# A change to a kernel

A Trainium2 kernel in Tile. Each change is traced through the code before it is run; then its result is given, and at the end why.

## The inputs

From the reference program:

~~~python
D_MODEL = 1024
BATCH = 1
SEQ = 256
DEPTH = 1
MOBA_HEADS = 8
MOBA_HEAD_DIM = 64
MOBA_WIDTH = MOBA_HEADS * MOBA_HEAD_DIM
MOBA_ROT_DIM = MOBA_HEAD_DIM // 4
MOBA_BLOCK = 256
MOBA_TOPK = 3
MOBA_Q_CHUNK = 128
MLA_HEADS = 8
MLA_NOPE = 64
MLA_ROPE = 32
MLA_V = 64
MLA_Q_LORA = 384
MLA_KV_LORA = 256
MLA_WIDTH = MLA_HEADS * MLA_V
MLA_Q_BLOCK = 128
ROPE_THETA = 500000.0
D_FF = 4 * D_MODEL
EPS = 1e-6
IN_WIDTH = 3 * MOBA_WIDTH + MLA_Q_LORA + MLA_KV_LORA + MLA_ROPE + 2 * D_MODEL
D_MIX = D_MODEL
D_A = D_MIX // 2
D_B = D_MIX - D_A
A_GROUPS = 8
A_GROUP_DIM = D_A // A_GROUPS
CHUNK = 128
B_HEADS = 8
HEAD_DIM = D_B // B_HEADS
DILATED_BRANCHES = ((128, 1), (512, 4), (2048, 16))
ROPE_THETA_2 = 10000.0
D_IN = 2 * D_A + 3 * D_B
N_KEYS = 128
N_EXPERTS = N_KEYS * N_KEYS
PEER_HEADS = 8
PEER_TOPK = 16
D_KEY = 256
PEER_TOKEN_BLOCK = 128
_drawn_inputs = setup_inputs
def setup_inputs(seed=0):
    out = dict(first_inputs(seed))
    for name, value in second_inputs(seed + 1).items():
        if name != "x":
            out[name + "_2"] = value
    return out
def setup_inputs(seed=0):
    import zlib
    import numpy as np
    out = dict(_drawn_inputs(seed))
    spreads = {}
    factors = {'b_gate': 8.0,
     'norm1_g_2': 3.334,
     'ln_v_g_2': 18.437,
     'ln_v_b_2': 17.411,
     'b_spatial_2': 18.636,
     'out_norm_a_g_2': 20.526,
     'out_norm_b_g_2': 18.256,
     'norm2_g_2': 14.881,
     'final_norm_g_2': 8.361}
    for name, (base, spread) in spreads.items():
        noise = np.random.default_rng([zlib.crc32(name.encode()), seed]).standard_normal(out[name].shape)
        drawn = base * np.exp(spread * noise) if base else spread * noise
        out[name] = __import__('jax').numpy.asarray(drawn.astype(out[name].dtype))
    for name, factor in factors.items():
        out[name] = (out[name] * factor).astype(out[name].dtype)
    return out
~~~

## The kernel

This version passes the check below. Parts that the changes do not touch are left out, as marked.

~~~python
from contextlib import ExitStack
import numpy as np
import concourse.bass as bass
import concourse.tile as tile
from concourse import mybir
from concourse._compat import with_exitstack
F32 = mybir.dt.float32
F32R = mybir.dt.float32r
I32 = mybir.dt.int32
U32 = mybir.dt.uint32
AF = mybir.ActivationFunctionType
OP = mybir.AluOpType
AX = mybir.AxisListType
PSUM = bass.MemoryType.PSUM
DRAM = bass.MemoryType.DRAM
P = 128
S = 256
TB = 2
D = 1024
KB = 8
EPS = 1e-6
NEG = -1.0e30
# ... lines 23 to 39 stand in the diff
def constants():
    c = np.zeros((P, C_N), np.float32)
    q = np.arange(P)[:, None]
    k = np.arange(P)[None, :]
    c[:, C_CAUS + 128:C_CAUS + 256] = np.where(k <= q, 0.0, NEG)
    for tb in range(TB):
        i = tb * P + np.arange(P)[:, None]
        j = np.arange(S)[None, :]
        n = (np.abs(i - j) <= 64).astype(np.float64) + ((i - j) % 4 == 0) + ((i - j) % 16 == 0)
        c[:, C_DIL + tb * S:C_DIL + (tb + 1) * S] = np.where(n > 0, 8.0 * np.log(np.maximum(n, 1.0)), NEG)
    inv = np.float32(1.0) / (np.float32(10000.0) ** (np.arange(0, 64, 2, dtype=np.float32) / np.float32(64)))
    for tb in range(TB):
        ang = (tb * P + np.arange(P, dtype=np.float32))[:, None] * inv[None, :]
        c[:, C_R2 + tb * 64:C_R2 + tb * 64 + 32] = np.cos(ang)
        c[:, C_R2 + tb * 64 + 32:C_R2 + tb * 64 + 64] = np.sin(ang)
    for o, r in ((0, 16), (8, 32)):
# ... lines 56 to 63 stand in the diff
    nc = tc.nc
    vec, act, pe, pool = nc.vector, nc.scalar, nc.tensor, nc.gpsimd
    const = ctx.enter_context(tc.tile_pool(name="const", bufs=1))
    ring = ctx.enter_context(tc.tile_pool(name="ring", bufs=1))
    small = ctx.enter_context(tc.tile_pool(name="small", bufs=4))
    hp = ctx.enter_context(tc.tile_pool(name="hp", bufs=1))
# ... lines 70 to 103 stand in the diff
    def after(first, second):
        tc.add_manual_dep(second.ins, first.ins.name, mybir.DependencyInfo(
            mybir.DependencyClass.NoSync, mybir.DependencyReason.DATA), reason="issue order")
    line = [True, None]
    late = []
    def matmul(p, x, y, start, stop):
        in_line(pe.matmul(p, x, y, start=start, stop=stop))
    def in_line(i):
        if line[0]:
            if line[1] is not None:
                after(line[1], i)
            line[1] = i
    def turn(out, src):
        in_line(pe.transpose(out, src, ident))
    def defer(n, f):
        late.append([n, f])
    def tick(n=1):
        for e in late:
            e[0] -= n
        due = [e for e in late if e[0] <= 0]
        late[:] = [e for e in late if e[0] > 0]
        for e in reversed(due):
            e[1]()
    def settle():
        while late:
            tick(100)
    def mm3(p, xh, xl, yh, yl, first, last):
        matmul(p, xh, yh, first, False)
# ... lines 132 to 135 left out
    def split(p, h, l):
        turned_[0] = act.activation(h, p, AF.Copy)
        vec.tensor_tensor(l, p, h.bitcast(F32), op=OP.subtract)
    def acc(shape):
        return ps.tile(shape, F32, name="acc", bufs=4)
    def mid(shape):
        return ps.tile(shape, F32, name="mid", bufs=2)
    def tps(shape):
        return ps.tile(shape, F32, name="tps", bufs=2)
    def rsqrt(s0, s1=0.0):
        x, x2, y, t, z = (small.tile([P, 1], F32, name=f"rs_{n}") for n in ("x", "x2", "y", "t", "z"))
        c = 0.375 * 0.375
        vec.tensor_scalar(x, s0, EPS, s1, op0=OP.add, op1=OP.add)
        vec.tensor_scalar(y.bitcast(I32), x.bitcast(I32), -0.5, float(0x5F3759DF), op0=OP.mult, op1=OP.add)
        vec.tensor_scalar(t, y, x, y, op0=OP.mult, op1=OP.mult)
        vec.tensor_scalar(t, t, -10.0 / 3.0, t, op0=OP.add, op1=OP.mult)
        vec.tensor_scalar(y, t, 5.0, y, op0=OP.add, op1=OP.mult)
        vec.tensor_scalar(x2, x, c, None, op0=OP.mult)
        vec.tensor_scalar(t, y, x2, y, op0=OP.mult, op1=OP.mult)
        vec.tensor_scalar(z, y, c, None, op0=OP.mult)
        vec.tensor_scalar(t, t, -10.0 / 3.0, t, op0=OP.add, op1=OP.mult)
        vec.tensor_scalar(z, t, 5.0, z, op0=OP.add, op1=OP.mult)
        return z
    def rstd(srcs, junk, n):
        s = small.tile([P, 2], F32, name="ssq")
        for i, src in enumerate(srcs):
            squared[0] = act.activation(junk[:, i * 512:i * 512 + src.shape[1]], src, AF.Square, scale=float(n) ** -0.5,
                                        accum_out=s[:, i:i + 1])
        return rsqrt(s[:, 0:1], s[:, 1:2] if len(srcs) > 1 else 0.0)
    def parts(pl=hp):
        return (pl.tile([P, TB, KB, P], F32R, name="hh"), pl.tile([P, TB, KB, P], F32R, name="hl"))
    def gain_row(pl, name, n, tag="gain", queue=pool):
        g = pl.tile([P, n], F32, name=tag, bufs=2 if tag == "gain" else 1)
        ap = a[name]
        queue.dma_start(out=g[:, :n], in_=bass.AP(tensor=ap.tensor, offset=ap.offset, ap=[[0, P], [1, n]]))
        return g[:, :n]
    def transpose_split(src, nk, dsth, dstl):
        for k0 in range(0, nk, 4):
            n = min(4, nk - k0)
            p = tps([P, 4, P])
            for k in range(n):
                turn(p[:, k, :], src[:, (k0 + k) * P:(k0 + k + 1) * P])
            split(p[:, :n, :], dsth[:, k0:k0 + n, :], dstl[:, k0:k0 + n, :])
    def norm_parts(wk, src, n, gain, dsth, dstl, wait):
        y = xp.tile([P, D], F32, name="ny", bufs=2)
        r = rstd([src[:, c:min(c + 512, n)] for c in range(0, n, 512)], y, n)
        for c in range(0, n, 512):
            e = min(c + 512, n)
            vec.scalar_tensor_tensor(y[:, c:e], src[:, c:e], r, gain[:, c:e], op0=OP.mult, op1=OP.mult)
        defer(wait, lambda: transpose_split(y[:, :n], n // P, dsth, dstl))
    def residual(wk, x, pp, gain):
        y = xp.tile([P, D], F32, name="ny", bufs=2)
        r = rstd(pp, y, D)
        for b in range(2):
            c = slice(b * 512, (b + 1) * 512)
            vec.scalar_tensor_tensor(y[:, c], pp[b], r, gain[:, c], op0=OP.mult, op1=OP.mult)
            vec.tensor_tensor(x[:, c], x[:, c], y[:, c], op=OP.add)
    def project(*args, **kw):
        for _ in projecting(*args, **kw):
            pass
    def projecting(xh, xl, nk, blocks, step=1, behind=(None, None)):
        got = []
        for i, (name, u0, units, w, emit, *engines) in enumerate(blocks):
            ws = []
            for n, pieces in enumerate(units):
                for (h, l), c in zip(weights(name, u0 + n, pieces, engines, behind[i]), pieces):
                    ws += [(h[:, j:j + w], l[:, j:j + w]) for j in range(0, c, w)]
            got.append((ws, w, emit))
        for tb in range(TB):
            for ws, w, emit in got:
                p = acc([P, 512])
# ... lines 207 to 213 left out
    def rows_product(xh, xl, name, done):
        ws = [w for u in range(4) for w in weights(name, u)]
        for tb in range(TB):
# ... lines 217 to 222 left out
            done(tb, pp)
    def station(*args):
        for _ in stations(*args):
            pass
    def stations(name, u, xh, xl, tile_, done, behind=None):
        w = weights(name, u, behind=behind)
        p = tile_([P, 2, S])
        for n in range(2):
            for k in range(KB):
                h, l = (y[:, k * P:(k + 1) * P] for y in w[n])
                mm3(p[:, n, :], h, l, xh[:, :, k, :], xl[:, :, k, :], k == 0, k == KB - 1)
                if n == 1 and k == KB - 1:
                    tick()
                    done(u, p)
                if k % 4 == 3:
                    yield
    def rope(dst, src, cos, sin, nh, half, wk):
        c = cos.unsqueeze(1).to_broadcast([P, nh, half])
        s = sin.unsqueeze(1).to_broadcast([P, nh, half])
        x1, x2 = src[:, :, :half], src[:, :, half:]
        for d, y1, y2, op in ((dst[:, :, :half], x1, x2, OP.subtract), (dst[:, :, half:], x2, x1, OP.add)):
            t = wk.tile([P, 2, 8, 32], F32, name="rope_t", bufs=2)
            ta, tb_ = t[:, 0, :nh, :half], t[:, 1, :nh, :half]
            vec.tensor_tensor(ta, y1, c, op=OP.mult)
            vec.tensor_tensor(tb_, y2, s, op=OP.mult)
            vec.tensor_tensor(d, ta, tb_, op=op)
    def attention(wk, heads, masks, causal, filler, ahead, at):
        keys = [P if causal and tb == 0 else S for tb in range(TB)]
        cols = [slice(tb * keys[0], tb * keys[0] + keys[tb]) for tb in range(TB)]
        blocks = [(0, 0), (0, 1), (1, 1)] if causal else [(0, 0), (0, 1), (1, 0), (1, 1)]
        sm = {}
        def scores_(i):
            q, k, v, scale, done = heads[i]
            p = mid([P, 512])
# ... lines 257 to 259 left out
            for tb in range(TB):
                matmul(p[:, cols[tb]], q[:, tb, :], k[:, :keys[tb] // P, :], True, True)
            for tb in range(TB):
                vec.tensor_tensor_reduce(s[:, cols[tb]], p[:, cols[tb]], masks[tb], 1.0, LOW, op0=OP.add, op1=OP.max,
                                         accum_out=m[:, tb:tb + 1])
            vec.tensor_scalar(m, m, -scale, None, op0=OP.mult)
            for tb in range(TB):
                act.activation(s[:, cols[tb]], s[:, cols[tb]], AF.Exp, bias=m[:, tb:tb + 1], scale=scale,
                               accum_out=r[:, tb:tb + 1])
            vec.reciprocal(r, r)
            for tb in range(TB):
                vec.tensor_scalar(s[:, cols[tb]], s[:, cols[tb]], r[:, tb:tb + 1], None, op0=OP.mult)
        def turned(i):
            s = sm[i]
            t = tps([P, 4, P])
            for n, (kt, tb) in enumerate(blocks):
                c = cols[tb].start + kt * P
                turn(t[:, n, :], s[:, c:c + P])
            sm[i] = wk.tile([P, 4, P], F32, name="at_t", bufs=3)
            act.activation(sm[i][:, :len(blocks), :], t[:, :len(blocks), :], AF.Copy)
        def values(i):
            p = acc([P, S])
            pair_ = [(p[64 * n:64 * n + 64], heads[i + n][2], sm.pop(i + n)) for n in range(2)]
# ... lines 283 to 290 left out
        for n, _ in enumerate(ahead):
            if n in at:
                scores_(at.index(n))
        for i in range(len(heads)):
            next(filler, None)
# ... lines 296 to 298 left out
            next(filler, None)
            if i % 2:
                values(i - 1)
        for _ in filler:
            pass
    def head(qT, kT, v, h, scale, done):
        return (qT(h), kT(h), lambda kt: v[:, kt, h * 64:(h + 1) * 64], scale, lambda p: done(h // 2, p))
    def heads_T(src, nblk, width, dst):
        def f():
            p = tps([P, 4, P])
            for b in range(nblk):
                turn(p[:width, b, :], src[:, b * width:(b + 1) * width])
            act.activation(dst[:width], p[:width, :nblk, :], AF.Copy)
# ... lines 312 to 314 left out
    def gelu(dst, p, wk):
        c = 0.044715
        y = wk.tile([P, 512], F32, name="at_s", bufs=3)
        x = wk.tile([P, 4, P], F32, name="at_t", bufs=3).rearrange("p a b -> p (a b)")
        act.activation(y, p, AF.Square)
        act.activation(x, p, AF.Copy, scale=0.5)
        vec.scalar_tensor_tensor(y, y, 1.0 / c, x, op0=OP.add, op1=OP.mult)
        act.activation(y, y, AF.Tanh, scale=float(2.0 * c * np.sqrt(2.0 / np.pi)))
# ... lines 323 to 335 stand in the diff
    b1b = ExitStack()
    wkb = b1b.enter_context(tc.tile_pool(name="wk1b", bufs=1, side="right"))
    hh, hl = parts()
    for tb in range(TB):
        norm_parts(wk, x[tb], D, g_pre, hh[:, tb], hl[:, tb], 1 + tb)
    tick()
# ... lines 342 to 352 left out
    def cnat(p):
        c = wk.tile([P, 512], F32, name="cnat", bufs=2)
        if p is not None:
            copied[0] = act.activation(c[:, :p.shape[1]], p, AF.Copy)
# ... lines 357 to 364 left out
    def emit_rot(dst):
        def emit(tb, p):
# ... lines 367 to 369 left out
            heads_T(c, 4, P, dst[:, tb])
        return emit
    def emit_va(tb, p):
        act.activation(va[:, tb, :], p, AF.Copy)
# ... lines 374 to 380 left out
    def emit_ukv(b):
        def emit(tb, p):
            pv = p.rearrange("p (h d) -> p h d", h=4)
            c = cnat(None)
            cv = c[:, :384].rearrange("p (h d) -> p h d", h=4)
            act.activation(cv[:, :, :64], pv[:, :, :64], AF.Copy)
            vec.tensor_copy(cv[:, :, 64:], krr[tb].to_broadcast([P, 4, 32]))
            vec.tensor_copy(vb[:, tb, b * 256:(b + 1) * 256].rearrange("p (h d) -> p h d", h=4), pv[:, :, 64:])
            heads_T(c[:, :384], 4, 96, kbT[:, tb, 4 * b:4 * b + 4, :])
        return emit
    whole = [(1024, 1024)] * 2
    project(hh, hl, KB, [(f"w_in_n{W1_BLOCKS[0][0]}", 0, [(768, 768)] * 2, 384, emit_cq)])
    cst = xp.tile([P, C_I50], F32, name="cst")
# ... lines 394 to 399 stand in the diff
    pool.dma_start(out=bgate, in_=a["b_gate"])
    posf = const.tile([P, TB], F32, name="posf")
    vec.tensor_copy(posf, post)
    rsin = const.tile([P, TB, 24], F32, name="rsin")
    rcos = const.tile([P, TB, 24], F32, name="rcos")
    ang = const.tile([P, TB, 24], F32, name="ang")
    trn = const.tile([P, TB, 24], F32, name="trn")
    hpi = const.tile([P, 1], F32, name="hpi")
    vec.memset(hpi, float(np.pi / 2))
    for tb in range(TB):
        vec.tensor_scalar(ang[:, tb, :], cst[:, C_FREQ:C_FREQ + 24], posf[:, tb:tb + 1], None, op0=OP.mult)
    vec.tensor_scalar(trn, ang, float(1.0 / (2.0 * np.pi)), 12582912.0, op0=OP.mult, op1=OP.add)
    vec.tensor_scalar(trn, trn, -12582912.0, None, op0=OP.add)
    rest = 2.0 * np.pi
    for bits in (8, 9, 9, 24):
        e = 2.0 ** (np.floor(np.log2(abs(rest))) - bits + 1)
        c = float(np.float32(np.round(rest / e) * e))
        rest -= c
        vec.scalar_tensor_tensor(ang, trn, -c, ang, op0=OP.mult, op1=OP.add)
# ... lines 419 to 422 left out
    vec.tensor_scalar(bgate, bgate, 0.5, None, op0=OP.mult)
# ... lines 424 to 429 left out
    def latent(b):
        yield from projecting(ckh, ckl, 2, [("w_ukv", b, [(1024,)], 512, emit_ukv(b))])
        yield from projecting(cqh, cql, 3, [("w_uq", b, [(768, 384)], 384, emit_uq(b))])
    for _ in latent(0):
        pass
# ... lines 435 to 439 left out
    gates = wkb.tile([P, 16, S], F32, name="gates")
    def out_parts(oh, ol):
        def done(n, p):
            split(p.rearrange("p (b t) -> p b t", b=TB), oh[:, :, n, :], ol[:, :, n, :])
        return done
# ... lines 445 to 447 left out
    def gating():
        for u in range(8):
            yield from stations("w_gate", u, hh, hl, acc, gate_done, copied[0] if u else None)
    def whole_head(t):
        return lambda h: t[:96, :, h, :]
    attention(wk, [head(pair(qaT), pair(kaT), va, h, 0.125, out_parts(oah, oal)) for h in range(8)]
              + [head(whole_head(qbT), whole_head(kbT), vb, h, 96.0 ** -0.5, out_parts(obh, obl)) for h in range(8)],
              caus, True, gating(), latent(1), (5, 7))
# ... lines 456 to 462 stand in the diff
        for n in range(2):
            n8 = 2 * u + n
            pp = [acc([P, S]) for _ in range(2)]
            for p, oh, ol, base in ((pp[0], oah, oal, 0), (pp[1], obh, obl, 4)):
                for k in range(4):
                    h, l = (w[:, (base + k) * P:(base + k + 1) * P] for w in ws[n])
                    mm3(p, h, l, oh[:, :, k, :], ol[:, :, k, :], k == 0, k == 3)
            ma = wkb.tile([P, S], F32, name="ma", bufs=2)
            mb = wkb.tile([P, S], F32, name="mb", bufs=2)
            vec.scalar_tensor_tensor(ma, gates[:, n8, :], 1.0, pp[0], op0=OP.add, op1=OP.mult)
            vec.scalar_tensor_tensor(mb, gates[:, 8 + n8, :], 1.0, pp[1], op0=OP.add, op1=OP.mult)
            vec.tensor_tensor(ma, ma, mb, op=OP.add)
            mv = ma.rearrange("p (b t) -> p b t", b=TB)
            act.activation(mh[:, :, n8, :], mv, AF.Copy, scale=0.5)
            vec.scalar_tensor_tensor(ml[:, :, n8, :], mv, 0.5, mh[:, :, n8, :].bitcast(F32), op0=OP.mult, op1=OP.subtract)
    b1b.close()
    b1b = ExitStack()
    wk = b1b.enter_context(tc.tile_pool(name="wkm", bufs=1, side="right", reuse_waits="tile"))
    hh, hl = parts(wk)
    gpm = gain_row(wk, "g_post_mix", D)
    gpr = gain_row(wk, "g_pre_mlp", D)
    def mixed(tb, pp):
# ... lines 485 to 501 stand in the diff
        act.activation(r, p, AF.Relu)
        vec.tensor_tensor(r, r, r, op=OP.mult)
        mf[u] = (wk.tile([P, 2, S], F32R, name="mfh", bufs=5), wk.tile([P, 2, S], F32R, name="mfl", bufs=5))
        split(r, *mf[u])
    def down(us, pp, done=None):
        ws = {u: weights("w_down", u, behind=squared[0]) for u in us}
        for tt in ([[0], [1]] if len(us) > 1 else [[0, 1]]):
            for u in us:
                for n in range(2):
                    for tb in tt:
                        t = slice(tb * P, (tb + 1) * P)
                        for b in range(2):
                            c = slice(b * 512, (b + 1) * 512)
# ... lines 515 to 517 left out
            if done:
                done(tt[0], pp[tt[0]])
# ... lines 520 to 523 left out
    def up_first(b):
        mf[2 * b], mf[2 * b + 1] = ([wk.tile([P, 2, S], F32R, name=n, bufs=5) for n in ("mfh", "mfl")] for _ in range(2))
        def emit(tb, p):
            t = slice(tb * P, (tb + 1) * P)
            r = wk.tile([P, 2, S], F32, name="mr", bufs=3).rearrange("p a b -> p (a b)")
            act.activation(r, p, AF.Relu)
            vec.tensor_tensor(r, r, r, op=OP.mult)
            def f():
                q = tps([P, 4, P])
                for k in range(4):
                    turn(q[:, k, :], r[:, k * P:(k + 1) * P])
# ... lines 535 to 537 left out
        return emit
    project(hh, hl, KB, [("w_up_n", 2 * b, whole, 512, up_first(b)) + (pool,pool,vec)*b for b in range(2)],
            behind=(None, turned_[0]))
    pp = None
    LAST = 4
# ... lines 543 to 556 stand in the diff
    b2 = ExitStack()
    wk = b2.enter_context(tc.tile_pool(name="wk2", bufs=1, side="right", reuse_waits="tile"))
    qT = wk.tile([P, TB, 4, P], F32, name="qT")
    kT = wk.tile([P, TB, 4, P], F32, name="kT")
    vd = wk.tile([P, TB, 512], F32, name="vd")
# ... lines 562 to 576 left out
    gn2 = gain_row(xp, "norm2_g", D)
    def emit_rot2(dst):
        def emit(tb, p):
# ... lines 580 to 583 left out
            heads_T(c, 4, P, dst[:, tb])
        return emit
    def emit_vd(tb, p):
        act.activation(vd[:, tb, :], p, AF.Copy)
    def emit_ua(tb, p):
        gelu(ua[:, tb, :], p, wk)
    def emit_v(tb, p):
# ... lines 591 to 597 left out
        vec.tensor_scalar(c, c, mv[:, 0:1], r, op0=OP.subtract, op1=OP.mult)
        pool.tensor_tensor(c, c, lng, op=OP.mult)
        pool.tensor_tensor(vn[:, tb, :], c, lnb, op=OP.add)
    mxh, mxl = parts(wk)
    xnh, xnl = parts()
# ... lines 603 to 605 left out
    sq = wk.tile([P, 4, S], F32, name="mix_sq")
    def dilated(n, p):
        act.activation(sq[:, n, :], p, AF.Square)
        pv = p.rearrange("p (b t) -> p b t", b=TB)
        h, l = mxh[:, :, 4 + n, :], mxl[:, :, 4 + n, :]
        act.activation(h, pv, AF.Copy, scale=ong_t[:, n:n + 1])
        vec.scalar_tensor_tensor(l, pv, ong_t[:, n:n + 1], h.bitcast(F32), op0=OP.mult, op1=OP.subtract)
    def gated():
        for u, emit in ((2, emit_v), (0, emit_ua)):
            yield from projecting(hh, hl, KB, [("w_in_2", u, whole, 512, emit)], 2)
    attention(wk, [head(pair(qT), pair(kT), vd, h, 0.125, dilated) for h in range(8)],
              [cst[:, C_DIL + tb * S:C_DIL + (tb + 1) * S] for tb in range(TB)], False, gated(),
              projecting(hh, hl, KB, [("w_in_2", 8, whole, 512, emit_vd)]), (9, 12))
    ws = {2 * u + n: w for u in (2, 3, 0, 1) for n, w in enumerate(weights("w_out_2", u))}
    def mixed_half(tb, first, r):
        for b in range(2):
            c = slice(b * 512, (b + 1) * 512)
            p = acc([P, 512])
            for k in range(first, first + 4):
                mm3(p, mxh[:, tb, k, :], mxl[:, tb, k, :], ws[k][0][:, c], ws[k][1][:, c], k == first, k == first + 3)
            yield lambda p=p, c=c: vec.scalar_tensor_tensor(x[tb][:, c], p, r[tb], x[tb][:, c], op0=OP.mult, op1=OP.add)
    gp = []
    for g0 in (0, 4):
        p = acc([P, 4, TB, 64])
# ... lines 630 to 632 left out
        gp.append(p)
    p = tps([P, TB, 2])
    for tb in range(TB):
        for n in range(4):
            matmul(p[:, tb, :], sq[:, n, tb * P:(tb + 1) * P], ones2, n == 0, n == 3)
    vec.tensor_scalar(ssq[:, 1, :], p[:, :, 0], 1.0 / 512.0, None, op0=OP.mult)
    ys = []
    for tb in range(TB):
        o = wk.tile([P, 512], F32, name="cnat", bufs=2)
        for p, g0 in zip(gp, (0, 4)):
            vec.tensor_tensor(o[:, g0 * 64:(g0 + 4) * 64].rearrange("p (g c) -> p g c", g=4), p[:, :, tb, :],
                              bsp[:, g0:g0 + 4].unsqueeze(2).to_broadcast([P, 4, 64]), op=OP.add)
        vec.tensor_tensor(o, o, ua[:, tb, :], op=OP.mult)
        y = xp.tile([P, D], F32, name="ny", bufs=2)
        act.activation(y[:, 512:], o, AF.Square, scale=512.0 ** -0.5, accum_out=ssq[:, 0, tb:tb + 1])
        vec.tensor_tensor(y[:, :512], o, ong, op=OP.mult)
        ys.append(y)
    rb = [rsqrt(ssq[:, 1, tb:tb + 1]) for tb in range(TB)]
    ra = [rsqrt(ssq[:, 0, tb:tb + 1]) for tb in range(TB)]
    for tb in range(TB):
        added = list(mixed_half(tb, 4, rb))
# ... lines 654 to 657 left out
    for tb in range(TB):
        for f in mixed_half(tb, 0, ra):
            f()
        tick()
        act.dma_start(out=xres[:, tb, :], in_=x[tb])
# ... lines 663 to 672 stand in the diff
            after(turns[0], i)
    def best16(vals, idx, src, n, first=False):
        w = pq.tile([P, P], F32, name="tk_w", bufs=2)
        i = vec.max(vals[:, 0:8], src)
        if first:
            turn_of(i)
        vec.max_index(idx[:, 0:8], vals[:, 0:8], src)
# ... lines 680 to 703 stand in the diff
        def emit(tb, p):
            y = pq.tile([P, 512], F32, name="qn", bufs=1)
            act.activation(y, p, AF.Copy)
            def f():
                t = tps([P, 4, P])
                for k in range(4):
                    turn(t[:, k, :], y[:, k * P:(k + 1) * P])
                q = pq.tile([P, 4, P], F32, name="q", bufs=2)
                act.activation(q, t, AF.Copy)
                defer(1, lambda: scores([(2 * b, tb), (2 * b + 1, tb)], lambda i, n: q[:, 2 * i + n, :]))
            defer(1, f)
        return emit
    def query_done(u, p):
# ... lines 717 to 839 stand in the diff
        last = len(us) > 1
        for blocks in ([[(0, 0), (0, 1)], [(1, 0)], [(1, 1)]] if last else [[(tb, b) for tb in range(TB) for b in range(2)]]):
            for u in us:
                for n in range(2):
                    for tb, b in blocks:
                        t = slice(tb * P, (tb + 1) * P)
                        c = slice(b * 512, (b + 1) * 512)
                        mm3(po[tb][b], wt[u][0][:, n, t], wt[u][1][:, n, t], ws[u][n][0][:, c], ws[u][n][1][:, c],
                            u + n == 0, u == NU - 1 and n == 1)
# ... lines 849 to 855 left out
    def finish(tb, b):
        c = slice(b * 512, (b + 1) * 512)
# ... lines 858 to 860 left out
        vec.tensor_tensor(y[:, tb, c], y[:, tb, c], po[tb][b], op=OP.add)
        act.activation(z[:, 0, c], y[:, tb, c], AF.Square, scale=float(D) ** -0.5, accum_out=s[:, b:b + 1])
        pool.tensor_tensor(y[:, tb, c], y[:, tb, c], gfin[:, c], op=OP.mult)
# ... lines 864 to 866 left out
        act.activation(y[:, tb, :512], y[:, tb, :512], AF.Copy, scale=r)
        act.dma_start(out=out[tb * P:(tb + 1) * P, :512], in_=y[:, tb, :512])
        vec.tensor_scalar(y[:, tb, 512:], y[:, tb, 512:], r, None, op0=OP.mult)
        nc.sync.dma_start(out=out[tb * P:(tb + 1) * P, 512:], in_=y[:, tb, 512:])
    pool.dma_start(out=y, in_=xres)
    ap = a["final_norm_g"]
# ... lines 873 to 881 stand in the diff
    us = []
    for n0, n in blocks:
        for g in range(0, k, group):
            us.append(r[g:g + group, :, n0:n0 + n].transpose(1, 0, 2).reshape(P, group * n))
    return np.ascontiguousarray(np.stack(us))
def _station(w):
    k, n = w.shape[0] // P, w.shape[1] // (2 * P)
    return np.ascontiguousarray(w.reshape(k, P, n, 2, P).transpose(2, 1, 3, 0, 4).reshape(n, P, 2 * k * P))
def _rows(w):
    k = w.shape[0] // (2 * P)
    return np.ascontiguousarray(w.reshape(k, 2, P, w.shape[1]).transpose(0, 2, 1, 3).reshape(k, P, -1))
def layout(i):
    i = {k: np.asarray(v) for k, v in i.items()}
    a = {"consts": constants(), "ident": np.eye(P, dtype=np.float32)}
    a["x"] = i["x"].reshape(TB, P, D)
    a["positions"] = np.ascontiguousarray(i["positions"].reshape(TB, P).T)
    a["b_gate"] = np.ascontiguousarray(i["b_gate"].reshape(16, P).T)
    a["b_spatial"] = np.ascontiguousarray(i["b_spatial_2"][0].T)
    a["sub_keys"] = np.ascontiguousarray(i["sub_keys_2"][0].transpose(2, 0, 1))
    a["w_spatial"] = np.ascontiguousarray(i["w_spatial_2"][0].transpose(2, 0, 1))
# ... lines 902 to 906 left out
    a["out_norm_gt"] = np.ascontiguousarray(i["out_norm_b_g_2"].reshape(4, P).T)
    w = i["w_in"][0]
    for n0, n in W1_BLOCKS:
        a[f"w_in_n{n0}"] = _cols(w, [(n0, n)], 4)
# ... lines 911 to 913 left out
    a["w_branch"] = _station(np.concatenate([i["w_branch_a"][0], i["w_branch_b"][0]], axis=0))
# ... lines 915 to 922 left out
    u = i["expert_u_2"][0].reshape(NCHUNK // 2, 2, P, KB, P)
    a["expert_u"] = np.ascontiguousarray(u.transpose(0, 4, 1, 3, 2).reshape(NCHUNK // 2, P, UCOLS))
    a["expert_v"] = _rows(i["expert_v_2"][0])
    return a
def kernel(**inputs):
    import concourse.bacc as bacc
    from concourse.bass_utils import run_bass_kernel_spmd
    nc = bacc.Bacc("TRN2", target_bir_lowering=False, num_devices=1)
    arrays, aps = {}, {}
    for n, v in layout(inputs).items():
        arrays[f"in_{n}_dram"] = v
        aps[n] = nc.dram_tensor(f"in_{n}_dram", v.shape, mybir.dt.from_np(v.dtype), kind="ExternalInput").ap()
    out = nc.dram_tensor("out_0_dram", (S, D), F32, kind="ExternalOutput").ap()
# ... lines 936 to 938 left out
    return r.results[0]["out_0_dram"].reshape(1, S, D)
~~~

## The check

Each version is built for the chip and then run in the instruction-level simulator with its race detector on. The run must end, and the outputs must be finite and agree with the reference within bounds. A version can fail by a data race, a semaphore race, a deadlock, NaN or inf, wrong values, a read of memory that it has not written, or a refusal by the build. The simulator fills memory that was never written with NaN and refuses most reads of bytes that still belong to an earlier tile. Tile gives a tile its slot at its first write; tiles of one tag take their slots in the order in which the code first writes them, while other ready work may be reordered; a deadlock over slots is found when the kernel is built.

## Change 1, to the kernel above

~~~diff
--- before.py
+++ after.py
@@ -23,17 +23,17 @@
 LOW = -3.0e38
 NE = 16384
 NCHUNK = NE // P
-NACT = 52
-NSC = 12
-QSTEPS = (13, 6)
 UCOLS = 2048
+HALF = 32
+WBUFS = 3
+RBUFS = 5
 C_CAUS = 0
 C_DIL = C_CAUS + 256
 C_R2 = C_DIL + 512
 C_FREQ = C_R2 + 128
 C_I50 = C_FREQ + 24
-C_TOK = C_I50 + 50
-C_N = C_TOK + 2
+C_I128 = C_I50 + 50
+C_N = C_I128 + 128
 STAIR = [(0, 0, 1, 16), (16, 1, 1, 8), (24, 2, 1, 5), (29, 3, 1, 4), (33, 4, 1, 3), (36, 5, 3, 2), (42, 8, 8, 1)]
 NCAND = 50
 W1_BLOCKS = [(1536, 384), (1920, 288), (0, 512), (512, 512), (1024, 512)]
@@ -56,8 +56,7 @@
         f = np.float32(500000.0) ** (-np.arange(r // 2, dtype=np.float32) * np.float32(2.0 / r))
         c[:, C_FREQ + o:C_FREQ + o + r // 2] = f
     c[:, C_I50:C_I50 + NCAND] = np.arange(NCAND)
-    c[:, C_TOK] = np.arange(P)
-    c[:, C_TOK + 1] = P + np.arange(P)
+    c[:, C_I128:C_I128 + P] = np.arange(P)
     return c
 @with_exitstack
 def block_kernel(ctx: ExitStack, tc: tile.TileContext, a, out, dbg=None):
@@ -70,34 +69,35 @@
     ps = ctx.enter_context(tc.tile_pool(name="ps", bufs=1, space=PSUM))
     dram = ctx.enter_context(tc.tile_pool(name="dram", bufs=1, space=DRAM))
     xres = dram.tile([P, TB, D], F32, name="xres")
-    gd = dram.tile([NE * S, 1], F32, name="gd")
     def dump(name, t):
         if dbg and name in dbg:
             for tb in range(TB):
                 act.dma_start(out=dbg[name][:, tb, :], in_=t[tb])
-    cycle, last_raw, last_split = [ring], [None], [None]
-    count = [0, 0]
+    cycle, raws, last_split = [ring] * WBUFS, [ring] * RBUFS, [None]
+    count, turn_raw = [0, 0], [0]
     helpers = [[vec, vec, pool]]
     loaded = {}
-    def load(name, u, n):
-        raw = ring.tile([P, UCOLS], F32, name="raw", bufs=3)
-        last_raw[0] = nc.sync.dma_start(out=raw[:, :n], in_=a[name][u])
+    def load(name, u, c0, n):
+        pl = raws[turn_raw[0] % len(raws)]
+        turn_raw[0] += 1
+        raw = pl.tile([P, 1024], F32, name="raw", bufs=raws.count(pl))
+        nc.sync.dma_start(out=raw[:, :n], in_=a[name][u][:, c0:c0 + n])
         return raw
     def weights(name, u, pieces=(1024, 1024), engines=(), behind=None):
-        raw = loaded.pop((name, u), None) or load(name, u, sum(pieces))
-        count[0] += 1
-        pl = cycle[count[0] % len(cycle)]
         got, c0 = [], 0
         for n in pieces:
-            h = pl.tile([P, 1024], F32R, name="wh", bufs=2 * cycle.count(pl) if len(cycle) > 1 else 4)
-            l = pl.tile([P, 1024], F32R, name="wl", bufs=2 * cycle.count(pl) if len(cycle) > 1 else 4)
-            i = act.activation(h[:, :n], raw[:, c0:c0 + n], AF.Copy)
+            pl = cycle[count[0] % len(cycle)]
+            count[0] += 1
+            raw = loaded.pop((name, u, c0), None) or load(name, u, c0, n)
+            h = pl.tile([P, 1024], F32R, name="wh", bufs=cycle.count(pl))
+            l = pl.tile([P, 1024], F32R, name="wl", bufs=cycle.count(pl))
+            i = act.activation(h[:, :n], raw[:, :n], AF.Copy)
             if behind is not None:
                 after(behind, i)
             count[1] += 1
             turns_ = engines or helpers[0]
             eng = turns_[count[1] % len(turns_)]
-            last_split[0] = eng.tensor_tensor(l[:, :n], raw[:, c0:c0 + n], h[:, :n].bitcast(F32), op=OP.subtract)
+            last_split[0] = eng.tensor_tensor(l[:, :n], raw[:, :n], h[:, :n].bitcast(F32), op=OP.subtract)
             got.append((h, l))
             c0 += n
         return got
@@ -323,13 +323,16 @@
         vec.scalar_tensor_tensor(dst, y, 1.0, x, op0=OP.add, op1=OP.mult)
     p1 = ExitStack()
     xp = p1.enter_context(tc.tile_pool(name="xp", bufs=1))
+    cycle[:] = [ring] * WBUFS + [xp]
+    raws[:] = [ring] * RBUFS + [xp]
     x = [xp.tile([P, D], F32, name=f"x{tb}") for tb in range(TB)]
     nc.sync.dma_start(out=x[0], in_=a["x"][0])
     g_pre = gain_row(xp, "g_pre_mix", D, queue=act)
     ident = const.tile([P, P], F32, name="ident")
     nc.sync.dma_start(out=ident, in_=a["ident"])
     first = f"w_in_n{W1_BLOCKS[0][0]}"
-    loaded[first, 0] = load(first, 0, 1536)
+    for c0 in (0, 768):
+        loaded[first, 0, c0] = load(first, 0, c0, 768)
     nc.sync.dma_start(out=x[1], in_=a["x"][1])
     b1 = ExitStack()
     wk = b1.enter_context(tc.tile_pool(name="wk1", bufs=1))
@@ -394,6 +397,7 @@
     nc.sync.dma_start(out=cst, in_=a["consts"][:, :C_I50])
     tok = const.tile([P, C_N - C_I50], F32, name="tok")
     pool.dma_start(out=tok, in_=a["consts"][:, C_I50:])
+    i50, i128 = tok[:, :NCAND], tok[:, NCAND:]
     post = const.tile([P, TB], I32, name="post")
     pool.dma_start(out=post, in_=a["positions"])
     bgate = const.tile([P, 16], F32, name="bgate")
@@ -456,7 +460,8 @@
     b1.close()
     b1 = ExitStack()
     wkx = b1.enter_context(tc.tile_pool(name="wkx", bufs=1, reuse_waits="tile"))
-    cycle[:] = [wkx, ring] * 2
+    mixed_cycle = [wkx, ring, wkx, ring, wkx, ring, wkx, xp]
+    cycle[:] = mixed_cycle
     mh, ml = parts()
     for u in range(4):
         ws = weights("w_branch", u)
@@ -485,17 +490,10 @@
         residual(wk, x[tb], pp, gpm)
         norm_parts(wk, x[tb], D, gpr, hh[:, tb], hl[:, tb], 1 + tb)
     rows_product(mh, ml, "w_out", mixed)
-    cycle[:] = [ring, wkx, ring, wkx, wk]
+    cycle[:] = [*mixed_cycle, wk, wk]
     dump("x1", x)
     gpo = gain_row(xp, "g_post_mlp", D)
     g_n1 = gain_row(xp, "norm1_g", D)
-    NZ = 32
-    gz = gd.rearrange("(n p f) o -> n p (f o)", p=P, n=NZ)
-    zero = wk.tile([P, NE * S // (P * NZ)], F32, name="zero")
-    vec.memset(zero, 0.0)
-    def zeros(n0, n1):
-        for n in range(n0, n1):
-            after(last_raw[0], nc.sync.dma_start(out=gz[n], in_=zero))
     mf = {}
     def up_done(u, p):
         r = wk.tile([P, 2, S], F32, name="mr", bufs=3)
@@ -543,14 +541,13 @@
     for u in range(16):
         if u >= 3 and u + 1 < 16:
             station("w_up", u - 3, hh, hl, mid, lambda v, p: up_done(v + 4, p))
-        zeros(2 * u, 2 * u + 2)
         if pp is None:
             pp = [[acc([P, 512]) for b in range(2)] for tb in range(TB)]
         if u < 16 - LAST:
             down([u], pp)
     down(range(16 - LAST, 16), pp, mlp_done)
     dump("x2", x)
-    cycle[:] = [ring, wkx] * 2
+    cycle[:] = mixed_cycle
     b1b.close()
     helpers[0] = [vec, pool]
     hh, hl = hn, hnl
@@ -663,10 +660,11 @@
         norm_parts(wk, x[tb], D, gn2, xnh[:, tb], xnl[:, tb], 1 + tb)
     dump("x3", x)
     b2.close()
+    late_pools = ExitStack()
+    sel = late_pools.enter_context(tc.tile_pool(name="sel", bufs=1, side="right", reuse_waits="tile"))
+    key1, key2, gwt = (sel.tile([P, S], F32, name=n) for n in ("key1", "key2", "gwt"))
     pqs = ExitStack()
     pq = pqs.enter_context(tc.tile_pool(name="pq", bufs=1, side="right", reuse_waits="tile"))
-    scattered = []
-    HG = 2
     turns = [None]
     def turn_of(i):
         if turns[0] is not None:
@@ -680,24 +678,22 @@
         vec.match_replace(w[:, :n], vals[:, 0:8], src, LOW)
         vec.max(vals[:, 8:16], w[:, :n])
         return vec.max_index(idx[:, 8:16], vals[:, 8:16], w[:, :n])
-    halves, ranked, done = {}, {}, set()
+    ranked, done = {}, set()
+    best = [(pq.tile([P, 8, 2, 16], F32, name=f"hv{tb}"), pq.tile([P, 8, 2, 16], U32, name=f"hi{tb}")) for tb in range(TB)]
     def scores(which, q):
         p = tps([P, 2, 2, P])
         for i in range(2):
             for n in range(2):
                 matmul(p[:, i, n, :], q(i, n), skey[:, n, :], True, True)
-        s = pq.tile([P, 2, 2, P], F32, name="sc", bufs=NSC // 2)
+        s = pq.tile([P, 2, 2, P], F32, name="sc", bufs=6)
         act.activation(s, p, AF.Copy)
         for i, w in enumerate(which):
             ranked[w] = s[:, i]
     def rank(h, tb):
-        if (h // HG, tb) not in halves:
-            halves[h // HG, tb] = (pq.tile([P, HG, 2, 16], F32, name=f"hv{h // HG}{tb}"),
-                                   pq.tile([P, HG, 2, 16], U32, name=f"hi{h // HG}{tb}"))
-        hv, hi = halves[h // HG, tb]
+        hv, hi = best[tb]
         s = ranked.pop((h, tb))
         for n in range(2):
-            i = best16(hv[:, h % HG, n, :], hi[:, h % HG, n, :], s[:, n, :], P, True)
+            i = best16(hv[:, h, n, :], hi[:, h, n, :], s[:, n, :], P, True)
         turns[0] = i
         done.add((h, tb))
     def query_first(b):
@@ -717,123 +713,172 @@
         q = pq.tile([P, 2, S], F32, name="q", bufs=2)
         act.activation(q, p, AF.Copy)
         defer(1, lambda: scores([(u + 4, 0), (u + 4, 1)], lambda i, n: q[:, n, i * P:(i + 1) * P]))
-    def pairs(g, tb):
-        hv, hi = halves[g, tb]
-        hf = pq.tile([P, HG, 2, 16], F32, name="hf")
+    def select_(tb):
+        hv, hi = best[tb]
+        hf = pq.tile([P, 8, 2, 16], F32, name="hf")
         turn_of(vec.tensor_scalar(hf[:, :, 0, :], hi[:, :, 0, :], 128.0, None, op0=OP.mult))
-        turn_of(vec.tensor_copy(hf[:, :, 1, :], hi[:, :, 1, :]))
-        cand = pq.tile([P, HG, NCAND], F32, name="cand")
-        ecand = pq.tile([P, HG, NCAND], F32, name="ecand")
+        vec.tensor_copy(hf[:, :, 1, :], hi[:, :, 1, :])
+        cand = pq.tile([P, 8, NCAND], F32, name="cand")
+        ecand = pq.tile([P, 8, NCAND], F32, name="ecand")
         for dst, src in ((cand, hv), (ecand, hf)):
             for o, i0, r, c in STAIR:
-                turn_of(vec.tensor_tensor(dst[:, :, o:o + r * c].rearrange("p h (r c) -> p h r c", c=c),
-                                          src[:, :, 0, i0:i0 + r].unsqueeze(3).to_broadcast([P, HG, r, c]),
-                                          src[:, :, 1, 0:c].unsqueeze(2).to_broadcast([P, HG, r, c]), op=OP.add))
-            yield
-        sc = pq.tile([P, HG, 16], F32, name="sc16")
-        pos = pq.tile([P, HG, 16], U32, name="pos")
-        posf = pq.tile([P, HG, 16], F32, name="posf")
-        ef = pq.tile([P, HG, 16], F32, name="ef")
-        i50 = tok[:, :NCAND]
-        for h in range(HG):
-            best16(sc[:, h, :], pos[:, h, :], cand[:, h, :], NCAND)
-            yield
+                i = vec.tensor_tensor(dst[:, :, o:o + r * c].rearrange("p h (r c) -> p h r c", c=c),
+                                      src[:, :, 0, i0:i0 + r].unsqueeze(3).to_broadcast([P, 8, r, c]),
+                                      src[:, :, 1, 0:c].unsqueeze(2).to_broadcast([P, 8, r, c]), op=OP.add)
+            yield 2.0
+        turns[0] = i
+        sc = pq.tile([P, 8, 16], F32, name="sc16")
+        pos = pq.tile([P, 8, 16], U32, name="pos")
+        posf = pq.tile([P, 8, 16], F32, name="posf")
+        ef = pq.tile([P, 8, 16], F32, name="ef")
+        gw = pq.tile([P, 8, 16], F32, name="gw")
+        gs = pq.tile([P, 8], F32, name="gs")
+        for h in range(8):
+            i = best16(sc[:, h, :], pos[:, h, :], cand[:, h, :], NCAND, True)
+            if h % 2:
+                turns[0] = i
+                yield 1.8
+        vec.tensor_tensor(gw, sc, sc[:, :, 0:1].to_broadcast([P, 8, 16]), op=OP.subtract)
+        act.activation(gw, gw, AF.Exp)
         vec.tensor_copy(posf, pos)
-        for h in range(HG):
-            for k in range(16):
-                junk = pq.tile([P, NCAND], F32, name="ejunk", bufs=3)
-                vec.scalar_tensor_tensor(junk, i50, posf[:, h, k:k + 1], ecand[:, h, :], op0=OP.is_equal,
-                                         op1=OP.mult, accum_out=ef[:, h, k:k + 1])
-                if k % 8 == 7:
-                    yield
-        lin = pq.tile([P, HG, 16], U32, name="lin", bufs=8)
-        turns[0] = vec.tensor_scalar(lin, ef, float(S), tok[:, NCAND + tb:NCAND + tb + 1], op0=OP.mult, op1=OP.add)
-        gw = pq.tile([P, HG, 16], F32, name="gw", bufs=8)
-        vec.tensor_tensor(gw, sc, sc[:, :, 0:1].to_broadcast([P, HG, 16]), op=OP.subtract)
-        act.activation(gw, gw, AF.Exp)
-        gs = pq.tile([P, HG], F32, name="gs")
+        for h in range(0, 8, 2):
+            eq = pq.tile([P, 2, 16, NCAND], F32, name="eq", bufs=1)
+            shape = [P, 2, 16, NCAND]
+            turn_of(vec.tensor_tensor(eq, i50.unsqueeze(1).unsqueeze(1).to_broadcast(shape),
+                                      posf[:, h:h + 2, :].unsqueeze(3).to_broadcast(shape), op=OP.is_equal))
+            yield 1.8
+            vec.tensor_tensor(eq, eq, ecand[:, h:h + 2, :].unsqueeze(2).to_broadcast(shape), op=OP.mult)
+            yield 1.8
+            turns[0] = vec.tensor_reduce(ef[:, h:h + 2, :], eq, axis=AX.X, op=OP.add)
+            yield 1.8
         vec.tensor_reduce(gs, gw, axis=AX.X, op=OP.add)
         vec.reciprocal(gs, gs)
-        vec.tensor_tensor(gw, gw, gs.unsqueeze(2).to_broadcast([P, HG, 16]), op=OP.mult)
-        halves[g, tb] = (lin, gw)
-        yield
-    waiting = [[]]
-    def scatter(h, tb):
-        if waiting:
-            waiting[0].append((h, tb))
-            return
-        lin, gw = halves[h // HG, tb]
-        for k in range(16):
-            d = pool.indirect_dma_start(
-                out=gd, out_offset=bass.IndirectOffsetOnAxis(ap=lin[:, h % HG, k:k + 1], axis=0),
-                in_=gw[:, h % HG, k:k + 1], in_offset=None, compute_op=OP.add)
-            for other, o in scattered:
-                if other == (h, tb) or other[1] != tb:
-                    tc.declare_no_dep(d.ins, o.ins, reason="other rows of the table")
-            after(pool_split[0], d)
-            scattered.append(((h, tb), d))
+        vec.tensor_tensor(gw, gw, gs.unsqueeze(2).to_broadcast([P, 8, 16]), op=OP.mult)
+        ei = pq.tile([P, 8, 16], I32, name="ei")
+        e1 = pq.tile([P, 8, 16], I32, name="e1")
+        f1 = pq.tile([P, 8, 16], F32, name="f1")
+        f2 = pq.tile([P, 8, 16], F32, name="f2")
+        vec.tensor_copy(ei, ef)
+        vec.tensor_scalar(e1, ei, 7, None, op0=OP.logical_shift_right)
+        vec.tensor_copy(f1, e1)
+        turns[0] = vec.scalar_tensor_tensor(f2, f1, -128.0, ef, op0=OP.mult, op1=OP.add)
+        yield 2.0
+        p = tps([P, 4, P])
+        for n, src in enumerate((f1, f2, gw)):
+            turn(p[:, n, :], src.rearrange("p h k -> p (h k)"))
+        t = slice(tb * P, (tb + 1) * P)
+        for n, dst in enumerate((key1, key2, gwt)):
+            act.activation(dst[:, t], p[:, n, :], AF.Copy)
+        yield 0.0
     def routing():
-        for g in range(4):
+        for h in range(8):
             for tb in range(TB):
-                for h in range(g * HG, (g + 1) * HG):
-                    while h < 8 and (h, tb) not in ranked and (h, tb) not in done:
-                        yield
-                    if (h, tb) in ranked:
-                        rank(h, tb)
-                        yield
-                yield from pairs(g, tb)
-                scatter(g * HG, tb)
-                if tb:
-                    scatter(g * HG + 1, 0)
-                    scatter(g * HG + 1, 1)
-                for h, t in list(ranked)[:2]:
-                    rank(h, t)
-                    yield
+                while (h, tb) not in ranked:
+                    yield None
+                rank(h, tb)
+                yield 2.8
+        for tb in range(TB):
+            yield from select_(tb)
+    later = routing()
+    owed = [0.0]
+    def route(us):
+        owed[0] += us
+        while owed[0] > 0:
+            c = next(later, None)
+            if c is None:
+                owed[0] = min(owed[0], 3.0)
+                return
+            owed[0] -= c
     helpers[0] = [pool]
-    later = routing()
     project(xnh, xnl, KB, [("w_query_n", 2 * b, whole, 512, query_first(b)) + (pool, vec) * b for b in range(2)],
             behind=(gate_split, turned_[0]))
-    for _ in range(QSTEPS[0]):
-        next(later)
+    route(20.0)
     for u in range(4):
         station("w_query", u, xnh, xnl, mid, query_done)
-        for _ in range(QSTEPS[1]):
-            next(later)
-    pool_split = last_split[:]
-    for h, tb in waiting.pop():
-        scatter(h, tb)
+        route(5.0)
     helpers[0] = [vec]
-    cycle[:] = [ring]
+    cycle[:] = [ring] * WBUFS
+    raws[:] = [ring] * RBUFS
     b1.close()
     p1.close()
     pk = ctx.enter_context(tc.tile_pool(name="pk", bufs=1, reuse_waits="tile"))
-    acts = {}
+    acts = [pk.tile([P, 2 * HALF, S], F32, name="acts0")]
+    NU = NCHUNK // 2
+    mixed_in = [0]
+    gelus = [0]
+    temp = []
     def u_done(u, p):
-        acts[u] = pk.tile([P, 2, S], F32, name="acts", bufs=NACT)
-        act.activation(acts[u], p, AF.Gelu_apprx_tanh)
+        t0 = 4 * mixed_in[0]
+        g = acts[u // HALF][:, 2 * (u % HALF):2 * (u % HALF) + 2, :]
+        if t0 < S:
+            act.activation(g[:, :, t0:], p[:, :, t0:], AF.Gelu_apprx_tanh)
+        if t0:
+            w = temp[0].tile([P, 2, S], F32, name="late", bufs=1)
+            act.activation(w[:, :, :t0], p[:, :, :t0], AF.Gelu_apprx_tanh)
+            vec.tensor_tensor(g[:, :, :t0], w[:, :, :t0], g[:, :, :t0], op=OP.mult)
+        gelus[0] = u + 1
     def u_unit(u):
-        station("expert_u", u, xnh, xnl, mid, u_done)
-    NU = NCHUNK // 2
-    for u in range(NACT):
-        u_unit(u)
-        for _ in range(2):
-            next(later, None)
-    for _ in later:
+        yield from stations("expert_u", u, xnh, xnl, mid, u_done)
+    for u in range(HALF):
+        for _ in u_unit(u):
+            pass
+        route(3.0)
+    route(1000.0)
+    pqs.close()
+    pk2 = late_pools.enter_context(tc.tile_pool(name="pk2", bufs=1, side="right", reuse_waits="tile"))
+    acts.append(pk2.tile([P, 2 * HALF, S], F32, name="acts1"))
+    abs_ = ExitStack()
+    ab = abs_.enter_context(tc.tile_pool(name="ab", bufs=1, side="right", reuse_waits="tile"))
+    temp.append(ab)
+    def weighted():
+        ready = []
+        banks = {}
+        def products(t, m1, m2):
+            j = t // 4
+            if t % 4 == 0:
+                banks[j] = acc([P, 4, P])
+            p = banks[j]
+            matmul(p[:, t % 4, :], m2, m1, True, True)
+            if t % 4 < 3:
+                return
+            ts = slice(4 * j, 4 * j + 4)
+            k = 2 * (gelus[0] - HALF)
+            pv = p.rearrange("p t c -> p c t")
+            g = acts[0][:, :, ts]
+            vec.tensor_tensor(g, g, pv[:, :P // 2, :], op=OP.mult)
+            if k:
+                g = acts[1][:, :k, ts]
+                vec.tensor_tensor(g, g, pv[:, P // 2:P // 2 + k, :], op=OP.mult)
+            if k < P // 2:
+                act.activation(acts[1][:, k:, ts], pv[:, P // 2 + k:, :], AF.Copy)
+            mixed_in[0] = j + 1
+        for t in range(S):
+            m1 = ab.tile([P, P], F32, name="m1", bufs=6)
+            m2 = ab.tile([P, P], F32, name="m2", bufs=6)
+            vec.tensor_scalar(m2, i128, key2[:, t:t + 1], None, op0=OP.is_equal)
+            vec.tensor_scalar(m1, i128, key1[:, t:t + 1], gwt[:, t:t + 1], op0=OP.is_equal, op1=OP.mult)
+            ready.append((t, m1, m2))
+            if len(ready) > 4:
+                products(*ready.pop(0))
+            if t % 2:
+                yield
+        while ready:
+            products(*ready.pop(0))
+            if len(ready) % 2 == 0:
+                yield
+    table = weighted()
+    for u in range(HALF, NU):
+        for _ in u_unit(u):
+            next(table, None)
+    for _ in table:
         pass
-    pqs.close()
-    pv = ctx.enter_context(tc.tile_pool(name="pv", bufs=1, reuse_waits="tile"))
-    gtab = {}
+    abs_.close()
+    pv = late_pools.enter_context(tc.tile_pool(name="pv", bufs=1, side="right", reuse_waits="tile"))
     po = [[acc([P, 512]) for b in range(2)] for tb in range(TB)]
     def v_units(us, done=None):
         ws, wt = {}, {}
         for u in us:
-            if u % 2 == 0:
-                gtab[u // 2] = pv.tile([P, 4, S], F32, name="gtab", bufs=2)
-                pool.dma_start(out=gtab[u // 2], in_=gd[u * 256 * S:(u + 2) * 256 * S].rearrange(
-                    "(c p t) o -> p c (t o)", p=P, t=S))
-            w = acts.pop(u)
-            d = vec.tensor_tensor(w, w, gtab[u // 2][:, 2 * (u % 2):2 * (u % 2) + 2, :], op=OP.mult)
-            after(last_split[0], d)
+            w = acts[u // HALF][:, 2 * (u % HALF):2 * (u % HALF) + 2, :]
             wt[u] = (pv.tile([P, 2, S], F32R, name="ah", bufs=2), pv.tile([P, 2, S], F32R, name="al", bufs=2))
             split(w, *wt[u])
             ws[u] = weights("expert_v", u)
@@ -873,9 +918,8 @@
     pool.dma_start(out=gfin, in_=bass.AP(tensor=ap.tensor, offset=ap.offset, ap=[[0, P], [1, D]]))
     for u in range(NU - 2):
         v_units([u])
-        if u + NACT < NU:
-            u_unit(u + NACT)
     v_units([NU - 2, NU - 1], finish)
+    late_pools.close()
 def _cols(w, blocks, group):
     k = w.shape[0] // P
     r = w.reshape(k, P, w.shape[1])
~~~

### Trace

1. Hunks in order.
- Constants: NACT, NSC, QSTEPS go; HALF=32, WBUFS=3, RBUFS=5 come; C_I128 replaces C_TOK.
- `constants()`: 128 columns of 0..127.
- `load`/`weights`: raw becomes 1024-wide per piece, tags `raw`, `wh`, `wl` sized by `raws.count(pl)` and `cycle.count(pl)`; `gd`, `last_raw` go.
- Prologue: xp joins both cycles; two 768-wide preloads.
- `i50`, `i128` name slices of `tok`.
- `mixed_cycle`: wkx 4, ring 3, xp 1; `wk` added twice for the MLP. The `gd` zeroing goes.
- `sel` pool: key1, key2, gwt.
- Ranking: `best`, `select_`, `route` replace pairs and scatter.
- Expert phase: acts0, acts1, `weighted`, pools `pk2` and `ab`, tag `late`; `acc` banks.
- `v_units`: reads acts in place; `gtab` goes; no later `u_unit`.

2. `weights` early. `cycle[:] = [ring] * WBUFS + [xp]` gives 3+1 = 4 pairs. The first project asks `[(768, 768)] * 2`, four pieces, all held in `got` before the tb loop. Four consecutive counts take each entry once: three ring, one xp. It fits. Raw: `loaded[first, 0, c0]` for c0 = 0 and 768 is popped under keys (name, 0, 0) and (name, 0, 768), since `c0 += n` runs at 768. The keys match.

3. `mixed_cycle`. `rows_product` takes four units of two pieces, 8 pairs against 4+3+1 = 8. Both `w_query` blocks take 2·4 = 8, and `w_out_2` also 8. `up_first` takes 8 with 10 present; `down(range(12, 16))` takes 8 of 10. Each fits, because every run of len(cycle) consecutive pieces meets each pool as often as its `bufs`.

4. Same question for the last setting: `cycle[:] = [ring] * WBUFS`. Every piece now goes to ring with `bufs=cycle.count(pl)` = 3, for both `wh` and `wl`. `stations("expert_u", ...)` takes one unit, two pieces: fits. `v_units([u])` takes two: fits, and the third slot lets one piece run ahead.

5. `v_units([NU - 2, NU - 1], finish)`, us = [62, 63]. The loop `for u in us:` runs `ws[u] = weights("expert_v", u)` twice before any product. `_rows` makes each unit 2·1024 columns and `pieces` defaults to (1024, 1024), so four `wh` tiles A, B (u=62) and C, D (u=63) are wanted. There are three slots. With the earlier units' tiles released, A, B, C fill them; D's first write, the Copy activation in `weights`, waits for A's release.

6. When is A released? `last` is true, so the block groups are [(0,0),(0,1)], [(1,0)], [(1,1)]. Group one runs u=62 n=0 (A), n=1 (B), u=63 n=0 (C), n=1 (D), for banks (0,0) and (0,1). Groups two and three repeat A, B, C, D for banks (1,0) and (1,1). The last read of A is therefore in group three, after D has been read in groups one and two.

7. Could the scheduler move group three's A products ahead of group one's D products, since the banks differ? Each product passes through `matmul`, which calls `in_line`: `if line[1] is not None: after(line[1], i)` chains every matmul to the preceding one with a NoSync edge while `line[0]` holds, and `line = [True, None]` starts it true. No printed line clears it; the left-out lines may, and are not guessed at. With the chain, D's write needs A's release, A's release needs group three, group three needs group one's D matmul, and that needs D's write. That is a closed cycle over slots.

8. Does the raw ring or `wl` relieve it? `raw` has 5 ring slots, enough for the four loads. `wl` also has 3 slots and the same four claims, so it has the same cycle. The removed code used `bufs ... 4` for a single-pool cycle, exactly these four pieces; the constant of the passing code was not slack.

9. The rest, briefly. `products`: `matmul(p[:, t % 4, :], m2, m1, True, True)` gives out[key2, key1], summed over the 128 (h,k) rows; duplicates of an expert therefore add. `pv` is [P, 128, 4]; chunks 0..63 go to acts0, the rest to acts1. At t = 3, gelus = 32 gives k = 0: acts1 receives a Copy of all 64 chunks. Some later unit u=48 with t0 = 4·`mixed_in`: columns t0.. get the gelu, columns below t0 get gelu times the stored table through `late`. At the last t0 can be 256, the plain branch is skipped, and all columns of acts1 were copied. Every acts1 byte is written before it is read in program order.

10. `table`: 32 units of 4 yields give 128 `next` calls, matching the 128 yields of odd t; the tail is drained by `for _ in table`. `po` then takes four `acc` tiles after the last bank is read; the counts agree.

11. `select_`: `ei` is int32 from exact integers below 16384; a shift by 7 gives the row key, and f2 = ef − 128·f1. `key1`, `key2`, `gwt` are written by the three Copies for both tb, before `weighted` is traced, because `route(1000.0)` covers roughly 45 + 60 µs of cost. All (h, tb) are ranked by then, since 32 stations have ticked the deferred scores; the `None` early return does not bite. `sc` has 6 slots for 8 tiles, freed by VectorE ranks that no PE result of the later tiles blocks.

12. PSUM: `acc` 4, `mid` 2, `tps` 2 banks, 8 in all, no new tag. Operands: GpSimd is given SBUF operands only in the new lines. Space in the expert phase: acts 64+64 KiB, hp 16, ring 20+24, sel 3, ab 8, about 199 KiB plus const and small; the homes of `y`, `z` and `gfin` are left out, so the total cannot be formed.

13. Weighing: the arithmetic of the new routing holds up. The certain fault on the printed lines is four simultaneous `wh`/`wl` tiles against three ring slots in the last `v_units`, with A's last read ordered behind D's first read. It should surface while the kernel is built, as a deadlock over slots. Remaining doubt is whether unseen lines relax the matmul chain, or whether the space total is refused first.

Verdict before the run: it deadlocks (chance of passing: 6 in 100).

### Result

The version deadlocked.

~~~text
DeadlockException: Deadlock detected!
Tile wh_14298 (needed by I-14300, InstActivation from kernel.py::94) is waiting for a slot of tag 'wh' (without tag= or offset=, a tile's tag is its name) of pool 'ring' (bufs=3); all of that tag's slots are held by wh_14276, wh_14282, wh_14292.
If the tiles on a line above must be live at the same time, raise bufs= for their tag or give some of them another tag.
  line 980, in kernel: with tile.TileContext(nc, schedule_with_timeline_sim=True) as tc:
~~~

## Trying a fix

Steps 5 to 7 found it. `wh_14298`, first written by I-14300, is D; `wh_14276`, `wh_14282` and `wh_14292` are A, B and C in the `bufs=3` of pool `ring`. One unit at a time needs only two tiles and no more space.

~~~diff
--- before.py
+++ after.py
@@ -883,5 +883,5 @@
             split(w, *wt[u])
             ws[u] = weights("expert_v", u)
-        last = len(us) > 1
+        last = done is not None
         for blocks in ([[(0, 0), (0, 1)], [(1, 0)], [(1, 1)]] if last else [[(tb, b) for tb in range(TB) for b in range(2)]]):
             for u in us:
@@ -917,7 +917,7 @@
     ap = a["final_norm_g"]
     pool.dma_start(out=gfin, in_=bass.AP(tensor=ap.tensor, offset=ap.offset, ap=[[0, P], [1, D]]))
-    for u in range(NU - 2):
+    for u in range(NU - 1):
         v_units([u])
-    v_units([NU - 2, NU - 1], finish)
+    v_units([NU - 1], finish)
     late_pools.close()
 def _cols(w, blocks, group):
~~~

Unit 62 now completes its products on all four banks before unit 63 asks for its two pieces, so at most two `wh` and two `wl` tiles are live together against three slots. The first and stop flags stay on units 0 and 63, and `finish` still follows grouped banks. The left-out end of `v_units` likely tests `last` or `done`. The main risk is a fault that the deadlock hid: the space total, a race, or a value. Chance of passing: 73 in 100.

The patched version passed the check.

The pass confirms that the slot deadlock is gone and no second fault shows in the simulator; the patched version was not run on a chip. The patch cures the fault and keeps `WBUFS = 3`. It gives up the joint grouping of the last two units, which let `finish` start on `(0, 0)` and `(0, 1)` before unit 62's other banks. "at most two" live tiles is false: the third slot lets unit 63's first piece be written ahead. The forecast guessed at the left-out end of `v_units`.

## Why change 1 failed

The rule is that pieces held at the same time may not outnumber their tag's slots when the first is read again after the last in an order that the scheduler cannot change, as the matmul chain fixes it here. Here `bufs=cycle.count(pl)` follows how often the pool stands in the cycle, and with one pool in the cycle that gives `WBUFS`. The same two-unit call stood in the passing kernel, where `else 4` gave a single-pool cycle a slot for each piece.

On a chip. The build stops while the instructions are being ordered, so no program exists and nothing reaches a chip.

The trace in hindsight. Steps 5 to 8 decided it.

Step 9 is false twice. "At t = 3, gelus = 32 gives k = 0": the product for t = 3 runs in the fourth `next(table, None)`, after `u_done` of unit 32, so gelus is 33, k is 2 and 62 chunks are copied. "At the last t0 can be 256": at unit 63 only 127 calls have run, products reach t = 249, and t0 is 248, so the plain branch is not skipped and writes the last 8 columns, which no Copy has filled by then.

Step 11 has one false figure: "roughly 45 + 60 µs" is 44.8 + 69.6.

Step 7 left unseen lines open on the chain; the result fits it holding. The space total that step 12 could not form raised no refusal, since the patched version, which adds no tile, passed.

To carry over. When a change ties a tag's `bufs` to how often its pool stands in a pool cycle, count for each setting of the cycle the most pieces held at once, above all in a final call that gathers several units and reads the first again after the last.
